# A change to a kernel

A Trainium2 kernel in raw Bass. Each change is traced through the code before it is run; then its result is given, and at the end why.

## The inputs

From the reference program:

~~~python
D_MODEL = 1024
BATCH = 1
SEQ = 256
DEPTH = 2
N_META = 16
D_CONV = 512
CONV_A_WIDTH = 3
DN_HEADS = 4
DN_HEAD_DIM = 128
DN_DIM = DN_HEADS * DN_HEAD_DIM
DN_CONV_WIDTH = 4
DN_CHUNK = 64
D_MIX = D_CONV + DN_DIM
IN_DIM = 3 * D_CONV + 4 * DN_DIM + 2 * DN_HEADS
SWA_HEADS = 16
SWA_KV_HEADS = 4
SWA_HEAD_DIM = 64
SWA_WINDOW = 128
SWA_BLOCK = 128
D_FF = 2816
FFN_CONV_WIDTH = 3
EPS = 1e-6
N_EVEN = (DEPTH + 1) // 2
N_ODD = DEPTH // 2
N_HEADS = 16
HEAD_DIM = D_MODEL // N_HEADS
D_FF_2 = 4 * D_MODEL
N_MIXERS = 2
N_A_LAYERS = (DEPTH + 1) // 2
N_B_LAYERS = DEPTH // 2
NUM_BUCKETS = 32
MAX_DISTANCE = 128
MOBA_BLOCK = 256
MOBA_TOPK = 3
MOBA_Q_CHUNK = 64
DSA_Q_LORA = 256
DSA_KV_LORA = 256
IDX_HEADS = 8
IDX_DIM = 64
DSA_TOPK_MAX = 256
DSA_Q_CHUNK = 128
DSA_IN_DIM = DSA_Q_LORA + DSA_KV_LORA + IDX_DIM + IDX_HEADS
NEG = -1e30
_drawn_inputs = setup_inputs
def setup_inputs(seed=0):
    out = dict(first_inputs(seed))
    for name, value in second_inputs(seed + 1).items():
        if name != "x":
            out[name + "_2"] = value
    return out
def setup_inputs(seed=0):
    import zlib
    import numpy as np
    out = dict(_drawn_inputs(seed))
    spreads = {}
    factors = {'swa_q_norm_w': 5.555,
     'swa_k_norm_w': 5.458,
     'swa_sinks': 8.0,
     'dsa_g_q_2': 3.002,
     'dsa_g_kv_2': 4.969}
    for name, (base, spread) in spreads.items():
        noise = np.random.default_rng([zlib.crc32(name.encode()), seed]).standard_normal(out[name].shape)
        drawn = base * np.exp(spread * noise) if base else spread * noise
        out[name] = __import__('jax').numpy.asarray(drawn.astype(out[name].dtype))
    for name, factor in factors.items():
        out[name] = (out[name] * factor).astype(out[name].dtype)
    return out
~~~

## The kernel

This version passes the check below. Parts that the changes do not touch are left out, as marked.

~~~python
from contextlib import ExitStack
import numpy as np
import concourse.bass as bass
from concourse import mybir
F32 = mybir.dt.float32
F32R = mybir.dt.float32r
ALU = mybir.AluOpType
ACT = mybir.ActivationFunctionType
AX_X = mybir.AxisListType.X
P = 128
D = 1024
KD = D // P
META = 16
SEQ = 256
T = META + SEQ
DFF = 2816
DFF2 = 4096
GATES = DFF // P
# ... lines 19 to 27 left out
LINEARS = (
    ("mix_in", 29, KD, 1, 1), ("mix_out", 8, KD, 1, 1),
    ("up0", 2 * GATES, KD, 1, 1), ("down0", 8, GATES, 2, 1),
    ("swa_in", 12, KD, 1, 1), ("swa_out", 8, KD, 1, 1),
    ("up1", 2 * GATES, KD, 1, 1), ("down1", 8, GATES, 2, 1),
    ("moba_in", 24, KD, 1, 1), ("moba_out", 8, KD, 1, 1),
    ("mlp_up0", DFF2 // P, KD, 1, 1), ("mlp_down0", 8, DFF2 // P, 4, 1),
    ("dsa_in", 6, KD, 1, 1), ("dsa_q", 12, 2, 1, 4), ("dsa_k", 8, 2, 1, 4), ("dsa_v", 2, KD, 1, 1),
    ("dsa_out", 8, KD, 1, 1),
    ("mlp_up1", DFF2 // P, KD, 1, 1), ("mlp_down1", 8, DFF2 // P, 4, 1),
# ... lines 38 to 59 left out
class Linear:
    def __init__(self, name, tiles, chunks, per_tile, per_piece, piece0, tile0):
        self.name, self.tiles, self.chunks = name, tiles, chunks
        self.per_tile, self.per_piece = per_tile, per_piece
        self.piece0, self.tile0 = piece0, tile0
# ... lines 65 to 72 left out
    return out, piece
LIN, NPIECES = plan()
WIDTHS = [lin.width for lin in LIN.values() for _ in range(lin.pieces)]
IN_UP = 3
def build(nc, x_t, weights, params_d, consts_d, rel_scratch, out_t):
    ctx = ExitStack()
    with ctx:
        sems = {}
        def S(name):
            if name not in sems:
                sems[name] = ctx.enter_context(nc.semaphore(name))
            return sems[name]
        base = (nc.sbuf_base + 31) // 32 * 32
        words = (nc.sbuf_usable_end - base) // 4 // 8 * 8
        ctx.enter_context(nc.sbuf_tensor("slab", [P, words], F32))
        top, where = [0], {}
        def place(at, name, shape, dt=F32):
            n = 1
            for s in shape[1:]:
                n *= s
            assert at + n <= words, (name, at + n, words)
            return nc.alloc_sbuf_tensor_at(name, shape, dt, offset=base + 4 * at), at + (n + 7) // 8 * 8
        def sb(name, shape, dt=F32):
            at = top[0]
            t, top[0] = place(at, name, shape, dt)
            where[t.name] = at
            return t
        raw = sb("raw", [P, RING, SLOT])
        w_hi = sb("w_hi", [P, RING, SLOT], F32R)
        w_lo = sb("w_lo", [P, RING, SLOT], F32R)
        h = sb("h", [P, KD, T])
        x_hi = sb("x_hi", [P, KD, T], F32R)
        x_lo = sb("x_lo", [P, KD, T], F32R)
        y_hi = sb("y_hi", [P, KD, T], F32R)
        y_lo = sb("y_lo", [P, KD, T], F32R)
        prm = sb("prm", [P, NPARAM])
        cst = sb("cst", [P, NCONST])
        rstd = sb("rstd", [P, T])
        std = sb("std", [P, T])
        sq = sb("sq", [P, T])
        acc = sb("acc", [P, T])
        eps = sb("eps", [P, 2])
        gb = sb("gb", [P, 2, IN_UP + T])
        cb = sb("cb", [P, 2, T])
        sg = sb("sg", [P, 2, T])
        vr = sb("vr", [P, 2, T])
        av = sb("av", [P, 2, T])
        small = sb("small", [P, 64])
        relv = sb("relv", [HEADS, VLEN])
        u_at = top[0]
        u_end = words
        a2, _ = place(u_at, "a2", [P, GATES, 2, T], F32R)
        m2, _ = place(u_at, "m2", [P, DFF2 // P, 2, SEQ], F32R)
        x2, _ = place(where[x_hi.name], "x2", [P, 2, KD, T], F32R)
        def U(specs, at):
            out = []
            for name, shape in specs:
                t, at = place(at, name, shape)
                out.append(t)
            assert at <= u_end, (specs[-1][0], at, u_end)
            return out
        def sb_alias(name, shape, over):
            return place(where[over.name], name, shape)[0]
        def C(name, n=P):
            a, w = CONST_AT[name]
            return cst[0:n, a:a + w]
        def prm_col(name, j=0, n=P):
            a = PARAM_AT[name][0] + j
            return prm[0:n, a:a + 1] if isinstance(a, int) else prm[0:n, bass.ds(a, 1)]
        bank = [ctx.enter_context(nc.psum_tensor(f"bank{i}", [P, 512], F32)) for i in range(8)]
        ident = C("ident")
        block = ctx.enter_context(nc.Block())
        landed = [S(f"landed{i}") for i in range(RING)]
        hi_ready = S("hi_ready")
        lo_ready = S("lo_ready")
        piece_used = S("piece_used")
        evac_done = S("evac_done")
        x_hi_ready, x_lo_ready = S("x_hi_ready"), S("x_lo_ready")
        y_hi_ready, y_lo_ready = S("y_hi_ready"), S("y_lo_ready")
        a_ready, a_hi_ready, a_lo_ready = S("a_ready"), S("a_hi_ready"), S("a_lo_ready")
        acc_done, ms_done, std_done, rstd_done = (S("acc_done"), S("ms_done"), S("std_done"),
                                                  S("rstd_done"))
        loaded = S("loaded")
        part_loaded = [S(f"part_loaded{i}") for i in range(KD // 2)]
        eps_set = S("eps_set")
        dve_own, act_own, pool_own = S("dve_own"), S("act_own"), S("pool_own")
        out_done = S("out_done")
        NORMS = {"mix_in": 0, "up0": 1, "swa_in": 2, "up1": 3, "moba_in": 4, "mlp_up0": 5,
                 "dsa_in": 6, "mlp_up1": 7, "final": 8}
        Y0 = {"mix_out": 0, "swa_out": 8, "moba_out": 16, "dsa_q": 24, "dsa_out": 28}
        A0 = {"down0": 0, "down1": GATES, "mlp_down0": 2 * GATES,
              "mlp_down1": 2 * GATES + DFF2 // P}
        PAIR0 = {"up0": 0, "up1": GATES}
        PART0 = {"dsa_q": 0, "dsa_k": 9}
        ACT0 = {"up0": 0, "up1": GATES, "mlp_up0": 2 * GATES, "mlp_up1": 2 * GATES + DFF2 // P}
        NORM_W = {"mix_in": ("attn_w", 0), "up0": ("ffn_w", 0), "swa_in": ("attn_w", 8),
                  "up1": ("ffn_w", 8), "moba_in": ("ln_attn", 0), "mlp_up0": ("ln_mlp", 0),
                  "dsa_in": ("ln_attn", 8), "mlp_up1": ("ln_mlp", 8)}
        RESID = {"mix_out": "up0", "down0": "swa_in", "swa_out": "up1", "down1": "moba_in",
                 "moba_out": "mlp_up0", "mlp_down0": "dsa_in", "dsa_out": "mlp_up1",
                 "mlp_down1": "final"}
        ORDER = [name for name, *_ in LINEARS]
# ... lines 175 to 181 stand in the diff
            if name == "swa_out" or (name == "up1" and t % 2 == 0):
                return META - LAG, SEQ + LAG
            return (META, SEQ) if name in SECOND or name in ("up1", "down1") else (0, T)
        def inputs(name, c, t=0):
            a, n = cols(name, t)
            if name in NORMS:
                return x_hi[:, c, a:a + n], x_lo[:, c, a:a + n]
            if name in ("down0", "down1"):
                return a2[:, c, 0, a:a + n], a2[:, c, 1, a:a + n]
            if name in ("mlp_down0", "mlp_down1"):
                return m2[:, c, 0, :], m2[:, c, 1, :]
            if name == "dsa_k":
                c += 2
            return y_hi[:, c, a:a + n], y_lo[:, c, a:a + n]
        def both_parts(name, c):
            if name in NORMS:
                return x2[:, :, c, META:T]
            return a2[:, c, :, META:T] if name == "down1" else m2[:, c, :, :]
        def at_piece(g, i=0, step=0):
            assert step % RING == 0
            return g % RING, g // RING + 1 + i * (step // RING)
        fin = sb_alias("fin", [P, KD, SEQ], y_hi)
        last_sq = sb_alias("last_sq", [P, SEQ], cb)
        f_std, f_rec = small[:, 0:2], small[:, 2:4]
        F_GROUPS = ((0, 3), (3, 3), (6, 1), (7, 1))
        def act_round(act, g, i=0, step=RING):
            if g >= END_PIECE:
                return
            slot, turn = at_piece(g, i, step)
            act.wait_ge(landed[slot], 16 * (g // RING + 1) + i * (16 * step // RING))
            if g >= RING:
                act.wait_ge(piece_used, g - RING + 1 + i * step)
            nc.scalar.activation(w_hi[:, slot, 0:WIDTHS[g]], raw[:, slot, 0:WIDTHS[g]],
                                 ACT.Copy).then_inc(hi_ready, 1)
        def dve_rest(dve, g, i=0, step=RING):
            if g >= END_PIECE:
                return
            slot, _ = at_piece(g, i, step)
            dve.wait_ge(hi_ready, g + 1 + i * step)
            nc.vector.tensor_tensor(w_lo[:, slot, 0:WIDTHS[g]], raw[:, slot, 0:WIDTHS[g]],
                                    w_hi[:, slot, 0:WIDTHS[g]].bitcast(F32),
                                    ALU.subtract).then_inc(lo_ready, 1)
        def wait_tile(eng, lin, t, i=0, step=0):
            if lin.per_piece > 1 and t % lin.per_piece < lin.per_piece - 1:
                inner = PART0[lin.name] + t // lin.per_piece * (lin.per_piece - 1) + t % lin.per_piece + 1
                eng.wait_ge(S("part_done"), inner)
                return
            pieces = (t // lin.per_piece + 1) * lin.per_tile
            eng.wait_ge(piece_used, lin.piece0 + pieces + i * (step * lin.per_tile // lin.per_piece))
        def tile_bank(lin, t):
            if lin is LIN["mix_in"] and t >= Q0:
                return bank[t % 2]
            if lin in (LIN["swa_in"], LIN["moba_in"]):
                return bank[(lin.tile0 + t) % 2]
            return bank[(lin.tile0 + t) % BANKS]
        def pe_tile(pe, lin, t, i=0, step=0, ready=None, part=None):
            a, n = cols(lin.name, t)
            out = tile_bank(lin, t)[:, 0:n]
            pair = tile_bank(lin, t)[:, 0:2 * n] if merged(lin, t) else None
            part = part or (0, lin.chunks)
            if part[0] == 0 and lin.tile0 + t >= BANKS:
                two = lin in (LIN["swa_in"], LIN["moba_in"]) or (lin is LIN["mix_in"] and t >= Q0)
                behind = 2 if two else BANKS
                pe.wait_ge(evac_done, lin.tile0 + t - behind + 1 + i * step)
            for q in range(lin.per_tile):
# ... lines 247 to 250 left out
                for c in range(max(0, part[0] - q * k), min(k, part[1] - q * k)):
# ... lines 252 to 258 left out
                    if merged(lin, t):
# ... lines 260 to 268 left out
        def norm_sum(pe, name):
            k = NORMS[name]
            a, n = (META, SEQ) if name in SECOND or name == "final" else (0, T)
# ... lines 272 to 274 left out
        def pe_linear(pe, name, tiles=None):
# ... lines 276 to 288 left out
            for t in range(begun):
                pe_tile(pe, lin, t, ready=ready if t == 0 else None, part=(chunk, KD))
            for t in range(begun, min(4, tiles)):
                pe_tile(pe, lin, t, ready=ready if t == 0 else None)
                if t == 0 and name in NORMS:
                    norm_sum(pe, name)
            rounds = tiles // 4 - 1
            if lin.per_piece == 1 and rounds > 0:
                with pe.Fori(0, rounds) as i:
                    for t in range(4):
                        pe_tile(pe, lin, 4 + t, i, 4)
                rest = range(4 * (rounds + 1), tiles)
            else:
                rest = range(4, tiles)
            for t in rest:
                pe_tile(pe, lin, t)
        def act_std(act, name):
            k = NORMS[name]
            n = SEQ if name in SECOND or name == "final" else T
            act.wait_ge(ms_done, k + 1)
            nc.scalar.activation(std[:, 0:n], bank[4][:, 0:n], ACT.Sqrt, bias=eps[:, 0:1],
                                 scale=1.0 / D).then_inc(std_done, 1)
        def dve_rstd(dve, name):
            k = NORMS[name]
            n = SEQ if name in SECOND or name == "final" else T
            dve.wait_ge(std_done, k + 1)
            nc.vector.reciprocal(rstd[:, 0:n], std[:, 0:n]).then_inc(rstd_done, 1)
            dve.wait_ge(rstd_done, k + 1)
        def norm_w(name, c):
            p, j = NORM_W[name]
            return prm_col(p, j + c)
        def act_x_hi(act, name, c):
            nc.scalar.activation(x_hi[:, c, :], h[:, c, :], ACT.Copy,
                                 scale=norm_w(name, c)).then_inc(x_hi_ready, 1)
        def dve_x_lo(dve, name, c):
            dve.wait_ge(x_hi_ready, 8 * NORMS[name] + c + 1)
            nc.vector.scalar_tensor_tensor(out=x_lo[:, c, :], in0=h[:, c, :], scalar=norm_w(name, c),
                                           in1=x_hi[:, c, :].bitcast(F32), op0=ALU.mult,
                                           op1=ALU.subtract).then_inc(x_lo_ready, 1)
        pool_count = [0]
        def pool_link(pool, ins):
            pool_count[0] += 1
            ins.then_inc(pool_own, 1)
            pool.wait_ge(pool_own, pool_count[0])
        def pool_squares(pool, c, last):
            if c == 0:
                ins = nc.gpsimd.tensor_tensor(acc[:], h[:, c, :], h[:, c, :], ALU.mult)
            else:
                pool_link(pool, nc.gpsimd.tensor_tensor(sq[:], h[:, c, :], h[:, c, :], ALU.mult))
                ins = nc.gpsimd.tensor_tensor(acc[:], acc[:], sq[:], ALU.add)
            if c == last:
                ins.then_inc(acc_done, 1)
            else:
                pool_link(pool, ins)
        dve_count, act_count = [0], [0]
        def dve_link(dve, ins):
            dve_count[0] += 1
            ins.then_inc(dve_own, 1)
            dve.wait_ge(dve_own, dve_count[0])
        def act_link(act, ins):
            act_count[0] += 1
            ins.then_inc(act_own, 1)
            act.wait_ge(act_own, act_count[0])
        def dve_resid(dve, name):
            lin = LIN[name]
            nxt = RESID[name]
            a, n = cols(name)
            for t in range(lin.tiles):
                short = lin.per_tile == 1
                if not short:
# ... lines 359 to 367 stand in the diff
                    dve_rest(dve, lin.piece0 + t + AHEAD)
                if t and nxt != "final":
                    dve_x_lo(dve, nxt, t - 1)
            if nxt != "final":
                dve_x_lo(dve, nxt, lin.tiles - 1)
            if lin.per_tile == 1:
                dve_rest(dve, lin.piece0 + lin.tiles - 1 + AHEAD)
        def act_resid(act, name):
            lin = LIN[name]
            for t in range(lin.tiles):
                if lin.per_tile > 1 or t == 0:
                    for q in range(lin.per_tile):
                        act_round(act, lin.piece0 + t * lin.per_tile + q + AHEAD)
                act.wait_ge(evac_done, lin.tile0 + t + 1)
                if RESID[name] != "final":
                    act_x_hi(act, RESID[name], t)
                else:
                    if t == KD - 1:
                        nc.scalar.activation(last_sq[:], h[:, t, META:T], ACT.Square).then_inc(S("last_squared"), 1)
                    nc.scalar.activation(fin[:, t, :], h[:, t, META:T], ACT.Copy,
                                         scale=prm_col("final", t)).then_inc(S("fin_scaled"), 1)
                if lin.per_tile == 1 and t < lin.tiles - 1:
                    act_round(act, lin.piece0 + t + 1 + AHEAD)
        def pool_resid(pool, name):
            lin = LIN[name]
            for t in range(lin.tiles - (RESID[name] == "final")):
                pool.wait_ge(evac_done, lin.tile0 + t + 1)
                pool_squares(pool, t, lin.tiles - 1 - (RESID[name] == "final"))
# ... lines 396 to 408 left out
        def dve_gated(dve, name):
            lin = LIN[name]
            p0 = PAIR0[name]
            a0 = ACT0[name]
            c0 = cols(name, 1)[0]
            def product(j, i):
                dve.wait_ge(S("silu_done"), p0 + j + 1 + 2 * i)
                dve.wait_ge(evac_done, lin.tile0 + 2 * j + 2 + 4 * i)
                nc.vector.tensor_tensor(av[:, j % 2, c0:], sg[:, j % 2, c0:], vr[:, j % 2, c0:],
# ... lines 418 to 423 left out
            def slot_a(j, i):
# ... lines 425 to 431 left out
                nc.vector.tensor_tensor(gb[:, j % 2, IN_UP + g0:], tile_bank(lin, 2 * j)[:, 0:n], rstd[:, g0:],
                                        ALU.mult).then_inc(evac_done, 1)
            def slot_b(j, i):
# ... lines 435 to 437 left out
                nc.vector.scalar_tensor_tensor(out=cb[:, j % 2, c0:], in0=g[:, IN_UP - 1 + c0:IN_UP - 1 + T],
                                               scalar=conv_w(name, 1, j + 2 * i), in1=cb[:, j % 2, c0:],
                                               op0=ALU.mult, op1=ALU.add).then_inc(S("tap2_done"), 1)
                wait_tile(dve, lin, 2 * j + 1, i, 4)
                nc.vector.tensor_tensor(vr[:, j % 2, c0:], tile_bank(lin, 2 * j + 1)[:, 0:T - c0], rstd[:, c0:],
                                        ALU.mult).then_inc(evac_done, 1)
                dve.wait_ge(S("tap2_done"), p0 + j + 1 + 2 * i)
                nc.vector.scalar_tensor_tensor(out=cb[:, j % 2, c0:], in0=g[:, IN_UP - 2 + c0:IN_UP - 2 + T],
                                               scalar=conv_w(name, 0, j + 2 * i), in1=cb[:, j % 2, c0:],
                                               op0=ALU.mult, op1=ALU.add).then_inc(S("conv_done"), 1)
# ... lines 448 to 452 left out
        def act_gated(act, name):
            lin = LIN[name]
            p0 = PAIR0[name]
            a0 = ACT0[name]
            c0 = cols(name, 1)[0]
            def high(j, i):
                act.wait_ge(a_ready, p0 + j + 1 + 2 * i)
                nc.scalar.activation(a2[:, j + 2 * i, 0, c0:], av[:, j % 2, c0:],
                                     ACT.Copy).then_inc(a_hi_ready, 1)
# ... lines 462 to 467 left out
            def slot_b(j, i):
                act_round(act, lin.piece0 + 2 * j + 1 + AHEAD, i, 4)
                act.wait_ge(evac_done, lin.tile0 + 2 * j + 1 + 4 * i)
                nc.scalar.activation(cb[:, j % 2, c0:], gb[:, j % 2, IN_UP + c0:], ACT.Copy,
# ... lines 472 to 474 left out
            def silu(j, i):
                act.wait_ge(S("conv_done"), p0 + j + 1 + 2 * i)
                nc.scalar.activation(sg[:, j % 2, c0:], cb[:, j % 2, c0:],
# ... lines 478 to 492 left out
        state, _ = place(xm_at, "state", [P, 2, 4, P])
        oT = place(where[y_hi.name] + 4 * T, "oT", [P, 4, T])[0]
        rr, at = place(where[y_lo.name] + 4 * T, "rr", [P, 512])
        vn, _ = place(at, "vn", [P, 512])
# ... lines 497 to 546 left out
        def dve_mix(dve, name):
# ... lines 548 to 550 left out
            def evict(t, dst, n=P):
                wait_tile(dve, lin, t)
                nc.vector.tensor_tensor(dst, tile_bank(lin, t)[0:n, 0:T], rstd[0:n, :],
# ... lines 554 to 558 left out
            def conv(u, between=None):
                g = gb[:, u % 2, :]
                dve.wait_ge(S("mix_tap3"), u + 1)
                for tap, done in ((2, S("mix_tap2")), (1, S("mix_tap1")), (0, S("mix_conv"))):
                    nc.vector.scalar_tensor_tensor(
                        out=cb[:, u % 2, :], in0=g[:, tap:tap + T], scalar=dn_w(tap, u),
                        in1=cb[:, u % 2, :], op0=ALU.mult, op1=ALU.add).then_inc(done, 1)
# ... lines 566 to 574 left out
            def gate_in(j):
                evict(GLU0 + 3 * j, vr[:, 0, :])
            def gate_val(j):
                evict(GLU0 + 3 * j + 1, vr[:, 1, :])
            def gate_conv(j):
                dve.wait_ge(S("glu_tap"), j + 1)
                for tap in (1, 0):
                    dve_link(dve, nc.vector.scalar_tensor_tensor(
                        out=cb[:, j % 2, :], in0=gb[:, j % 2, 1 + tap:1 + tap + T],
                        scalar=prm_col("conv_a", tap * 4 + j), in1=cb[:, j % 2, :],
                        op0=ALU.mult, op1=ALU.add))
            def gate_out(j):
                t = GLU0 + 3 * j + 2
                evict(t, sg[:, 0, :])
                dve.wait_ge(evac_done, lin.tile0 + t + 1)
                nc.vector.tensor_tensor(av[:, j % 2, :], cb[:, j % 2, :], sg[:, 0, :],
# ... lines 591 to 606 left out
            def x_next(level, n):
# ... lines 608 to 610 left out
                if n and level < 7:
# ... lines 612 to 615 left out
                    for r in HALVES:
                        x = quarter(xt_of(n)[r, 0:w], level, r.start // 64, 1)
                        ins = nc.vector.tensor_tensor(x, x, packed_half(INV[n][r, 0:2 * c], level, r.start // 64),
# ... lines 619 to 632 left out
            def q_turned(n):
# ... lines 634 to 637 left out
                dve_link(dve, nc.vector.scalar_tensor_tensor(
# ... lines 639 to 643 left out
            def state_of(n):
# ... lines 645 to 647 left out
                for hd in range(4):
# ... lines 649 to 651 left out
                    else:
                        ins = nc.vector.scalar_tensor_tensor(
                            out=state[:, n, hd, :], in0=state[:, n - 1, hd, :], scalar=glast[:, n, hd:hd + 1],
                            in1=SU[:, hs], op0=ALU.mult, op1=ALU.add)
                ins.then_inc(S("state_ready"), 1)
            def residual(n):
# ... lines 658 to 660 left out
                for hd in range(4):
                    hs = slice(hd * P, (hd + 1) * P)
                    ins = nc.vector.scalar_tensor_tensor(
                        out=rr[0:c, hs], in0=KS[0:c, hs], scalar=negc[0:c, n, hd:hd + 1],
                        in1=bv[0:c, n, hs], op0=ALU.mult, op1=ALU.add)
# ... lines 666 to 683 left out
            def o_low(n):
                t0, c = CH[n]
                dve.wait_ge(*((S("on_hi"), n + 1) if n < 2 else (y_hi_ready, Y0["mix_out"] + 8)))
                ins = nc.vector.tensor_tensor(y_lo[:, 4:8, t0:t0 + c], zs[:, :, t0:t0 + c],
# ... lines 688 to 702 left out
            dve.wait_ge(evac_done, lin.tile0 + BA + 1)
            nc.vector.tensor_scalar(g3[0:4, :], braw[0:4, :], prm_col("dt_bias", 0, 4), 0.0, ALU.add,
# ... lines 705 to 711 left out
            nc.vector.tensor_tensor(relv[:], bank[7][0:HEADS, 0:VLEN], C("future", HEADS),
                                    ALU.add).then_inc(S("rel_ready"), 1)
# ... lines 714 to 719 left out
            dve_link(dve, nc.vector.tensor_tensor(g3[0:4, :], g3[0:4, :], g2[0:4, :], ALU.add))
            dve_link(dve, nc.vector.tensor_scalar(g3[0:4, :], g3[0:4, :], small[0:4, 0:1], -1.0,
                                                  ALU.mult, ALU.mult))
            for t0, c in CH:
                nc.vector.tensor_tensor_scan(ba[0:4, t0:t0 + c], C("ones", 4)[:, 0:1].to_broadcast([4, c]),
                                             g3[0:4, t0:t0 + c], 0.0, ALU.mult,
                                             ALU.add).then_inc(S("rows_ready"), 1)
# ... lines 727 to 821 left out
        def act_mix(act, name):
# ... lines 823 to 825 left out
            def tap3(u):
                act.wait_ge(evac_done, lin.tile0 + CONV_TILES[u] + 1)
                if u > 1:
                    act.wait_ge(S("mix_silu"), u - 1)
                nc.scalar.activation(cb[:, u % 2, :], gb[:, u % 2, IN_UP:], ACT.Copy,
                                     scale=dn_w(3, u)).then_inc(S("mix_tap3"), 1)
            def silu(u):
                f = CONV_ROWS[u]
                act.wait_ge(S("mix_conv"), u + 1)
                nc.scalar.activation(qkv[:, f, :], cb[:, u % 2, :], ACT.Silu).then_inc(S("mix_silu"), 1)
            def glu_tap(j):
# ... lines 837 to 839 left out
                nc.scalar.activation(cb[:, j % 2, :], gb[:, j % 2, IN_UP:], ACT.Copy,
                                     scale=prm_col("conv_a", 8 + j)).then_inc(S("glu_tap"), 1)
            def rows(dst, banks, n, count, factor):
                c = CH[n][1]
                act.wait_ge(S("rows_done"), count)
                for hd in range(4):
                    hs = slice(hd * P, (hd + 1) * P)
                    ins = nc.scalar.activation(dst[0:c, n, hs], banks[n][0:c, hs], ACT.Copy,
                                               scale=cexp[0:c, n, factor + hd:factor + hd + 1])
                ins.then_inc(S("rows_read"), 1)
            def x_rows(n):
                c = CH[n][1]
                act.wait_ge(p_done[n], 1)
                nc.scalar.activation(xm_of(n)[0:c, 0:4 * c], INV[n][0:c, 0:4 * c],
                                     ACT.Copy).then_inc(p_ready[n], 1)
            def p_copy(level, n):
                c = CH[n][1]
                act.wait_ge(p_done[n], level)
                if n:
                    if level < 7:
                        for r in HALVES:
                            ins = nc.scalar.activation(quarter(p_of(n)[r, 0:4 * c], level, r.start // 64, 0),
                                                       packed_half(INV[n][r, 0:2 * c], level, r.start // 64), ACT.Copy)
                    else:
                        ins = nc.scalar.activation(half(p_of(n)[64:128, 0:4 * c], 7, 0),
                                                   packed(INV[n][64:128, 0:2 * c], 7), ACT.Copy)
                    ins.then_inc(p_ready[n], 1)
                    return
                nc.scalar.activation(half(p_of(n)[0:c, 0:4 * c], level, 0), packed(INV[n][0:c, 0:2 * c], level),
                                     ACT.Copy).then_inc(p_ready[n], 1)
# ... lines 870 to 876 left out
            def new_values(n):
# ... lines 878 to 881 left out
                nc.scalar.activation(vn[0:c, :], VN[0:c, :], ACT.Copy).then_inc(S("vn_ready"), 1)
            def outputs(n):
# ... lines 884 to 886 left out
                nc.scalar.activation(oT[:, :, t0:t0 + c], o, ACT.Copy).then_inc(S("o_ready"), 1)
# ... lines 888 to 910 left out
            act.wait_ge(evac_done, lin.tile0 + BA + 1)
# ... lines 912 to 922 left out
            act_link(act, nc.scalar.activation(colsb[0:META, 0, :], cols_ps[0:META, 0, 0:4], ACT.Copy))
            act_link(act, nc.scalar.activation(colsb[:, 1:3, :], cols_ps[:, 1:3, 0:4], ACT.Copy))
# ... lines 925 to 951 left out
            for k in range(4):
                act.wait_ge(evac_done, lin.tile0 + Z_TILES[k] + 1)
# ... lines 954 to 1015 left out
            for n, (t0, c) in enumerate(CH):
                act.wait_ge(S("on_out"), n + 1)
                nc.scalar.activation(y_hi[:, 4:8, t0:t0 + c], zs[:, :, t0:t0 + c], ACT.Copy).then_inc(
                    *((S("on_hi"), 1) if n < 2 else (y_hi_ready, 4)))
        def y_high(act, name, c, y, count, a=0, n=T):
            act.wait_ge(S("y_ready"), count)
            nc.scalar.activation(y_hi[:, c, a:a + n], y, ACT.Copy).then_inc(y_hi_ready, 1)
        def pool_mix(pool, name):
# ... lines 1024 to 1034 left out
            def glu(j):
                pool.wait_ge(evac_done, LIN[name].tile0 + GLU0 + 3 * j + 2)
                nc.gpsimd.tensor_tensor(gb[:, j % 2, IN_UP:], vr[:, 0, :], vr[:, 1, :],
# ... lines 1038 to 1086 left out
        def pe_mix(pe, name):
# ... lines 1088 to 1249 left out
            pe.wait_ge(evac_done, lin.tile0 + 9)
# ... lines 1251 to 1358 left out
            pe.wait_ge(evac_done, lin.tile0 + GLU0 + 11)
# ... lines 1360 to 1363 left out
        class Pairs:
            def __init__(self, name, y, wa, wb, first, extra, q, k, v, bias_a, bias_b, scale, tiles,
# ... lines 1366 to 1375 left out
                self.s = {k: S(f"pair_{k}") for k, _ in signals}
                self.before = {k: paired.get(k, 0) for k, _ in signals}
# ... lines 1378 to 1427 left out
        def pair_reduce(dve, at, p):
            for j in range(2):
# ... lines 1430 to 1437 left out
                for (x, c0, w), src, bias in zip(at.parts(), (0, at.wa), (at.bias_a(u), at.bias_b(u))):
                    nc.vector.tensor_tensor_reduce(
                        out=at.slot(u)[:, c0:c0 + w], in0=at.score_bank(u)[:, src:src + w], in1=bias,
                        scale=at.scale(u, x), scalar=GONE if at.extra else -GONE, op0=ALU.add,
# ... lines 1442 to 1468 left out
        def pair_low(dve, at, p):
            dve.wait_ge(y_hi_ready, Y0[at.y] + p + 1)
            nc.vector.tensor_tensor(y_lo[:, p, META:T], at.out(p)[:, 0:SEQ],
# ... lines 1472 to 1484 left out
        def pair_copies(act, at, p):
            for j in range(2):
                at.wait(act, "turned", 2 * p + j + 1)
                nc.scalar.activation(at.pt[:, p % 2, j, :], TURN_BANKS[j][:, 0:3 * P],
                                     ACT.Copy).then_inc(at.s["pt"], 1)
        def pair_high(act, at, p):
            at.wait(act, "o", p + 1)
            nc.scalar.activation(y_hi[:, p, META:T], at.out(p)[:, 0:SEQ], ACT.Copy).then_inc(y_hi_ready, 1)
# ... lines 1493 to 1512 left out
        SWA0 = LIN["swa_in"].tile0
# ... lines 1514 to 1517 left out
        def dve_swa(dve, name):
            lin = LIN[name]
            def tile(t):
                wait_tile(dve, lin, t)
                nc.vector.tensor_tensor(qs[:, SWA_AT[t], :], tile_bank(lin, t)[:, 0:T], rstd[:],
# ... lines 1523 to 1551 left out
            def meta_scores():
                dve.wait_ge(S("meta_pe"), 1)
                dve.wait_ge(S("rq_ready"), HEADS)
                dve_link(dve, nc.vector.tensor_tensor(
                    heads, META_IN[0:META, 0:256].rearrange("p (u k) -> p u k", k=META),
                    rqm[:].unsqueeze(2).to_broadcast([META, HEADS, META]), ALU.mult))
                dve_link(dve, nc.vector.tensor_reduce(mst[:, 0, :], heads, AX_X, ALU.max))
                sinks = prm[0:META, PARAM_AT["sinks"][0]:PARAM_AT["sinks"][0] + HEADS]
                dve_link(dve, nc.vector.tensor_tensor(mst[:, 0, :], mst[:, 0, :], sinks, ALU.max))
# ... lines 1561 to 1563 left out
            def meta_norm():
                dve.wait_ge(S("meta_act"), 2)
                dve_link(dve, nc.vector.tensor_reduce(mst[:, 2, :], heads, AX_X, ALU.add))
                dve_link(dve, nc.vector.tensor_tensor(mst[:, 2, :], mst[:, 2, :], mst[:, 1, :], ALU.add))
                dve_link(dve, nc.vector.reciprocal(mst[:, 3, :], mst[:, 2, :]))
# ... lines 1569 to 1592 left out
        def act_swa(act, name):
            lin = LIN[name]
            def squares_mean(t):
                act.wait_ge(S("rq_sum"), t + 1)
                nc.scalar.activation(msm[:, 2 * t:2 * t + 2], bank[7][0:META, 64 + 2 * t:66 + 2 * t], ACT.Copy,
                                     bias=EPS, scale=1.0 / HD).then_inc(S("ms_ready"), 1)
                nc.scalar.activation(msv[:, 4 * t:4 * t + 4], bank[7][:, 4 * t:4 * t + 4], ACT.Copy, bias=EPS,
# ... lines 1600 to 1611 left out
            nc.scalar.activation(vrow[:].rearrange("p c v -> p (c v)"), bank[6][:],
                                 ACT.Copy).then_inc(S("swa_act"), 1)
            act.wait_ge(S("swa_pe"), 5)
            act.wait_ge(S("swa_zeroed"), 5)
            for j in range(2):
                nc.scalar.activation(vmbd[HD * j:HD * j + META, :, HD * j:HD * (j + 1)],
                                     bank[5][HD * j:HD * j + META, 0:2 * P].rearrange("p (f v) -> p f v", f=2)[
                                         :, :, HD * j:HD * (j + 1)], ACT.Copy).then_inc(S("swa_act"), 1)
            act_round(act, lin.piece0 + 5 + AHEAD)
            for p in range(SWA_STEPS):
                if p:
                    pair_copies(act, swa, p - 1)
                    act.wait_ge(S("firsts_turned"), p)
                    nc.scalar.activation(ptx[:, (p - 1) % 2, :], bank[7][:, 2 * P:4 * P],
                                         ACT.Copy).then_inc(S("firsts_copied"), 1)
# ... lines 1627 to 1643 left out
                if p == 7:
                    act.wait_ge(S("meta_pe"), 2)
                    nc.scalar.activation(ptm[:], META_OUT[:, 0:P], ACT.Copy).then_inc(S("meta_act"), 1)
                    act.wait_ge(S("meta_pe"), 3)
                    nc.scalar.activation(y_hi[:, :, 0:META],
                                         META_OUT[:, P:2 * P].rearrange("p (t q) -> p t q", q=META),
                                         ACT.Copy).then_inc(S("meta_act"), 1)
# ... lines 1651 to 1781 left out
        qm, vrow_m, sm_m, pt_m, st_m = U([
            ("qm", [P, 24, SEQ]), ("vrow_m", [P, 2, D]), ("sm_m", [P, 4, 3 * P]),
# ... lines 1784 to 1793 left out
        def load_bias(act, dst, u0, n, done):
            act.dma_start(dst[:, u0:u0 + n, :], bass.AP(rel_scratch.tensor, P - 1 + u0 * P * VLEN,
                                                        [[VLEN - 1, P], [P * VLEN, n], [1, 2 * P]])
                          ).then_inc(done, 16)
        def dve_moba(dve, name):
            lin = LIN[name]
            def tile(t):
                wait_tile(dve, lin, t)
                dst, n = qm[:, 8 * (t % 3) + t // 3, :], SEQ
                if t % 3 == 0:
                    nc.vector.scalar_tensor_tensor(out=dst, in0=tile_bank(lin, t)[:, 0:n],
                                                   scalar=HD ** -0.5, in1=rstd[:, 0:n], op0=ALU.mult,
                                                   op1=ALU.mult).then_inc(evac_done, 1)
                else:
                    nc.vector.tensor_tensor(dst, tile_bank(lin, t)[:, 0:n], rstd[:, 0:n],
# ... lines 1809 to 1832 left out
        def act_moba(act, name):
# ... lines 1834 to 1840 left out
            for p in range(HEADS // 2):
# ... lines 1842 to 1846 left out
                nc.scalar.activation(vrow_m[:, :, p * P:(p + 1) * P],
                                     bank[7][:, 0:SEQ].rearrange("p (c k) -> p c k", c=2),
                                     ACT.Copy).then_inc(S("mv_ready"), 1)
# ... lines 1850 to 1857 left out
        def pe_moba(pe, name):
            lin = LIN[name]
            out = LIN["moba_out"]
            def value_turn(p):
                pe.wait_ge(evac_done, lin.tile0 + 3 * p + 3)
# ... lines 1863 to 1869 left out
                pe.wait_ge(y_lo_ready, Y0["moba_out"] + c + 1)
            pe_linear(pe, name, 3)
            for p in range(HEADS // 2):
                t = 3 * p + 3
                pe.wait_ge(evac_done, lin.tile0 + 3 * p + 2)
                pair_scores(pe, moba, p)
                value_turn(p)
                if t < lin.tiles:
                    pe_tile(pe, lin, t)
                    pe_tile(pe, lin, t + 1)
                    pair_turn(pe, moba, p)
                    pe_tile(pe, lin, t + 2)
                    pe.wait_ge(S("mv_ready"), p + 1)
                    pair_values(pe, moba, p)
                else:
                    pe_tile(pe, out, 0, ready=early, part=(0, MOBA_EARLY))
                    moba.wait(pe, "max", 2 * HEADS)
                    pe_tile(pe, out, 1, part=(0, MOBA_EARLY))
                    pair_turn(pe, moba, p)
                    pe_tile(pe, out, 2, part=(0, 4))
                    pe.wait_ge(S("mv_ready"), p + 1)
                    pair_values(pe, moba, p)
                    pe_tile(pe, out, 2, part=(4, MOBA_EARLY))
        def mlp_rounds(eng, lin, slot):
            for t in range(4):
                slot(t, 0)
            with eng.Fori(0, lin.tiles // 4 - 1) as i:
                for t in range(4, 8):
# ... lines 1898 to 1903 stand in the diff
                                        m2[:, t + 4 * i, 0, :].bitcast(F32),
                                        ALU.subtract).then_inc(a_lo_ready, 1)
            def slot(t, i):
# ... lines 1907 to 1930 stand in the diff
                                     ACT.Square).then_inc(a_hi_ready, 1)
            mlp_rounds(act, lin, slot)
            squares(lin.tiles - 1, 0)
        (ds_, qq, kk, vrow_d, bias_d, sm_d, pt_d, st_d) = U([
            ("ds_", [P, 6, SEQ]), ("qq", [P, 12, SEQ]), ("kk", [P, 8, SEQ]), ("vrow_d", [P, 2, D]),
            ("bias_d", [P, HEADS, 2 * P]), ("sm_d", [P, 6, 3 * P]), ("pt_d", [P, 2, 2, 3 * P]),
            ("st_d", [P, HEADS, 8])], u_at)
        sm_at = u_at + 26 * SEQ + 2 * D + HEADS * 2 * P
        sqd, _ = place(sm_at + 18 * P, "sqd", [P, 4, SEQ])
        rl, _ = place(sm_at, "rl", [P, 4, 3 * P])
        score = sb_alias("score", [P, 3 * P], vr)
        pick = place(where[av.name], "pick", [P, 3 * P], F32R)[0]
        ident_r = place(where[sg.name], "ident_r", [P, P], F32R)[0]
        head_w = small[:, 8:24]
        top8 = small[:, 24:40]
        c_std, c_rec = small[:, 40:44], small[:, 44:48]
        DSA_EARLY = 5
        dsa = Pairs(
            "dsa", "dsa_out", 2 * P, P, 0, 0,
            lambda p, r, g: qq[r, p, P * g:P * (g + 1)],
            lambda p, r, g: kk[r, p, 0:P * (g + 1)],
            lambda p, j, chunk: vrow_d[:, chunk, (2 * p + j) * HD:(2 * p + j + 1) * HD],
            lambda u: bias_d[:, u, :], lambda u: bias_d[:, u, P:2 * P], lambda u, x: -1.0,
            (sm_d, pt_d, st_d), 6, ((bank[0], bank[1]), (bank[2], bank[3])), (bank[6], bank[7]), True)
        def dve_dsa(dve, name):
            lin, q, k, v = LIN[name], LIN["dsa_q"], LIN["dsa_k"], LIN["dsa_v"]
            def reciprocals(g):
                dve.wait_ge(S("c_std_ready"), g + 1)
                nc.vector.reciprocal(c_rec[:, 2 * g:2 * g + 2],
                                     c_std[:, 2 * g:2 * g + 2]).then_inc(S("c_rec_ready"), 1)
            def normed(g):
                dve.wait_ge(S("c_spread"), g + 1)
                for f in (2 * g, 2 * g + 1):
                    nc.vector.scalar_tensor_tensor(
                        out=ds_[:, f, :], in0=ds_[:, f, :], scalar=prm_col("g_kv" if g else "g_q", f % 2),
                        in1=bank[5 - g][:, 0:SEQ], op0=ALU.mult, op1=ALU.mult).then_inc(S("c_ready"), 1)
# ... lines 1967 to 1973 left out
            for t in range(6):
# ... lines 1975 to 1978 left out
                nc.vector.tensor_tensor(ds_[:, t, :], tile_bank(lin, t)[:, 0:SEQ], rstd[:, 0:SEQ],
# ... lines 1980 to 1982 left out
                if t == 4:
                    dve.wait_ge(evac_done, lin.tile0 + 2)
# ... lines 1985 to 1988 left out
            for t in range(4):
                wait_tile(dve, q, t)
                nc.vector.tensor_copy(qq[:, 8 + t, :], tile_bank(q, t)[:, 0:SEQ]).then_inc(evac_done, 1)
# ... lines 1992 to 1999 left out
            for hd in range(8):
                dve.wait_ge(S("relu_done"), hd + 1)
                for x, (c0, w, w0) in enumerate(groups):
# ... lines 2003 to 2005 left out
                    nc.vector.scalar_tensor_tensor(
                        out=score[:, c0:c0 + w], in0=rl[:, hd % 4, c0:c0 + w],
                        scalar=head_w[:, w0 + hd:w0 + hd + 1], in1=prev, op0=ALU.mult,
                        op1=ALU.add).then_inc(S("score_done"), 1)
            dve_rest(dve, v.piece0)
            for r in range(TOPK // 8):
                if r == 0:
                    dve_rest(dve, v.piece0 + 1)
                for x, (c0, w, _) in enumerate(groups):
# ... lines 2015 to 2019 left out
                for x, (c0, w, _) in enumerate(groups):
# ... lines 2021 to 2037 left out
        def act_dsa(act, name):
# ... lines 2039 to 2043 left out
            def high(g):
                for f in (2 * g, 2 * g + 1):
                    act.wait_ge(S("c_ready"), f + 1)
                    nc.scalar.activation(y_hi[:, f, META:T], ds_[:, f, :], ACT.Copy).then_inc(y_hi_ready, 1)
            def keep(lin, t, dst, scale=1.0):
                wait_tile(act, lin, t)
                nc.scalar.activation(dst, tile_bank(lin, t)[:, 0:SEQ], ACT.Copy,
# ... lines 2051 to 2074 left out
            act.wait_ge(evac_done, q.tile0 + 4)
# ... lines 2076 to 2094 left out
            for b in range(4):
                ins = nc.scalar.activation(vrow_d[:, b // 2, 512 * (b % 2):512 * (b % 2 + 1)], bank[4 + b][:],
                                           ACT.Copy)
# ... lines 2098 to 2106 left out
        def pool_dsa(pool, name):
            lin = LIN[name]
            for f in range(4):
                pool.wait_ge(evac_done, lin.tile0 + f + 1)
                nc.gpsimd.tensor_tensor(sqd[:, f, :], ds_[:, f, :], ds_[:, f, :],
                                        ALU.mult).then_inc(S("sqd_ready"), 1)
        def pe_dsa(pe, name):
# ... lines 2114 to 2152 left out
            pe.wait_ge(evac_done, lin.tile0 + 6)
# ... lines 2154 to 2160 left out
            pe.wait_ge(evac_done, q.tile0 + 4)
# ... lines 2162 to 2192 left out
            pe.wait_ge(evac_done, k.tile0 + 8)
# ... lines 2194 to 2197 left out
            pe.wait_ge(evac_done, v.tile0 + 2)
# ... lines 2199 to 2216 left out
        def dve_final(dve):
            dve.wait_ge(std_done, NORMS["final"] + 1)
            nc.vector.reciprocal(f_rec, f_std).then_inc(rstd_done, 1)
            dve.wait_ge(S("fin_scaled"), KD)
            dve.wait_ge(S("f_spread"), 1)
            for c, n in F_GROUPS:
                nc.vector.tensor_tensor(fin[:, c:c + n, :], fin[:, c:c + n, :],
                                        bank[6][:, 0:SEQ].unsqueeze(1).to_broadcast([P, n, SEQ]),
# ... lines 2225 to 2241 left out
        for nm in ORDER:
# ... lines 2243 to 2252 left out
            elif nm in ("mlp_up0", "mlp_up1"):
# ... lines 2254 to 2261 left out
        def _(sp):
# ... lines 2263 to 2268 left out
            for name in ORDER:
                lin = LIN[name]
                g = lin.piece0
                if lin is LIN["mix_in"]:
                    load(lin, g)
                    for c in range(0, KD, 2):
# ... lines 2275 to 2305 left out
        def _(act):
# ... lines 2307 to 2309 left out
            for c in range(KD):
# ... lines 2311 to 2314 left out
            for c in range(KD):
# ... lines 2316 to 2320 left out
        def _(dve):
# ... lines 2322 to 2326 left out
            for c in range(KD):
# ... lines 2328 to 2331 left out
            dve.wait_ge(S("x_squared"), KD)
            dve_link(dve, nc.vector.tensor_tensor(sqb[:, 0:4, :], sqb[:, 0:4, :], sqb[:, 4:8, :], ALU.add))
            dve_link(dve, nc.vector.tensor_tensor(sqb[:, 0:2, :], sqb[:, 0:2, :], sqb[:, 2:4, :], ALU.add))
            nc.vector.tensor_tensor(acc[:], sqb[:, 0, :], sqb[:, 1, :], ALU.add).then_inc(acc_done, 1)
# ... lines 2336 to 2340 left out
        def _(pe):
# ... lines 2342 to 2345 left out
        def _(pool):
            for name in ORDER:
                SECTIONS["pool"][name](pool, name)
def rel_bucket(dist):
# ... lines 2350 to 2353 left out
    return np.where(dist < exact, dist, np.minimum(large, BUCKETS - 1))
def constants():
# ... lines 2356 to 2383 left out
    put("future", np.broadcast_to(np.where(dist < 0, NEG, 0.0)[None, :], (HEADS, VLEN)))
    for name, q0, n in (("swa1", META + P, T), ("swa0", META, META + P)):
        rel = q0 + np.arange(P)[:, None] - np.arange(n)[None, :]
        keep = (np.arange(n)[None, :] < META) | ((rel >= 0) & (rel < P))
        put(name, np.where(keep, 0.0, NEG))
    m = np.arange(META)
    put("meta", np.where(m[:, None] >= m[None, :], 0.0, NEG))
    put("causal", np.where(np.arange(2 * P)[None, :] <= P + np.arange(P)[:, None], 0.0, NEG))
    return out
def blocks(w, name):
    lin = LIN[name]
# ... lines 2395 to 2405 left out
def lay_out(a):
# ... lines 2407 to 2430 left out
    qkv_w = a["moba_w_qkv_2"][0].reshape(D, 3, KD, P).transpose(0, 2, 1, 3)
# ... lines 2432 to 2466 left out
    x_t = np.ascontiguousarray(h0.T).reshape(KD, P, T)
    return x_t, weights, prm
def kernel(**inputs):
# ... lines 2470 to 2478 left out
    out = nc.dram_tensor("out", (KD, P, SEQ), F32, kind="ExternalOutput").ap()
    build(nc, ap["x_t"], {k: ap[f"w_{k}"] for k in weights}, ap["prm"], ap["cst"], rel, out)
    r = run_bass_kernel_spmd(nc, [arrays], core_ids=[0])
    return r.results[0]["out"].reshape(D, SEQ).T[None]
~~~

## The check

Each version is built for the chip and then run in the instruction-level simulator with its race detector on. The run must end, and the outputs must be finite and agree with the reference within bounds. A version can fail by a data race, a semaphore race, a deadlock, NaN or inf, wrong values, a read of memory that it has not written, or a refusal by the build. The simulator fills memory that was never written with NaN and refuses most reads of bytes that still belong to an earlier tile.

## Change 1, to the kernel above

~~~diff
--- before.py
+++ after.py
@@ -175,7 +175,7 @@
         END_PIECE = LIN[ORDER[-1]].piece0 + LIN[ORDER[-1]].pieces
         SECOND = set(name for name, *_ in LINEARS[8:])
         LAG = 2
-        MERGED = ("down1", "mlp_down0", "mlp_down1")
+        MERGED = ("mlp_up0", "mlp_up1")
         def merged(lin, t):
             return lin.name in MERGED and (lin.name not in RESID or t < lin.tiles - 1)
         def cols(name, t=0):
@@ -359,9 +359,6 @@
                     for q in range(lin.per_tile):
                         dve_rest(dve, lin.piece0 + t * lin.per_tile + q + AHEAD)
                 wait_tile(dve, lin, t)
-                if merged(lin, t):
-                    dve_link(dve, nc.vector.tensor_tensor(h[:, t, a:a + n], tile_bank(lin, t)[:, n:2 * n],
-                                                          h[:, t, a:a + n], ALU.add))
                 nc.vector.tensor_tensor(h[:, t, a:a + n], tile_bank(lin, t)[:, 0:n], h[:, t, a:a + n],
                                         ALU.add).then_inc(evac_done, 1)
                 if short and t < lin.tiles - 1:
@@ -1898,6 +1895,7 @@
                     slot(t, i)
         def dve_mlp(dve, name):
             lin = LIN[name]
+            u0 = ACT0[name] - ACT0["mlp_up0"]
             def low(t, i):
                 dve.wait_ge(a_hi_ready, ACT0[name] + t + 1 + 4 * i)
                 nc.vector.tensor_tensor(m2[:, t + 4 * i, 1, :], av[:, t % 2, 0:SEQ],
@@ -1907,24 +1905,31 @@
                 dve_rest(dve, lin.piece0 + t + AHEAD, i, 4)
                 if t == 0:
                     dve_rstd(dve, name)
-                wait_tile(dve, lin, t, i, 4)
-                nc.vector.scalar_tensor_tensor(out=vr[:, t % 2, 0:SEQ], in0=tile_bank(lin, t)[:, 0:SEQ],
-                                               scalar=0.0, in1=rstd[:, 0:SEQ], op0=ALU.max,
-                                               op1=ALU.mult).then_inc(evac_done, 1)
+                dve.wait_ge(S("half_ready"), u0 + t + 1 + 4 * i)
+                nc.vector.tensor_tensor(cb[:, t % 2, 0:SEQ], tile_bank(lin, t)[:, 0:SEQ], cb[:, t % 2, 0:SEQ],
+                                        ALU.add).then_inc(evac_done, 1)
                 if t:
                     low(t - 1, i)
+                dve.wait_ge(evac_done, lin.tile0 + t + 1 + 4 * i)
+                nc.vector.scalar_tensor_tensor(out=vr[:, t % 2, 0:SEQ], in0=cb[:, t % 2, 0:SEQ],
+                                               scalar=0.0, in1=rstd[:, 0:SEQ], op0=ALU.max,
+                                               op1=ALU.mult).then_inc(S("relu_ready"), 1)
             mlp_rounds(dve, lin, slot)
             low(lin.tiles - 1, 0)
         def act_mlp(act, name):
             lin = LIN[name]
+            u0 = ACT0[name] - ACT0["mlp_up0"]
             def slot(t, i):
                 act_round(act, lin.piece0 + t + AHEAD, i, 4)
                 if t == 0:
                     act_std(act, name)
                 else:
                     squares(t - 1, i)
+                wait_tile(act, lin, t, i, 4)
+                nc.scalar.activation(cb[:, t % 2, 0:SEQ], tile_bank(lin, t)[:, SEQ:2 * SEQ],
+                                     ACT.Copy).then_inc(S("half_ready"), 1)
             def squares(t, i):
-                act.wait_ge(evac_done, lin.tile0 + t + 1 + 4 * i)
+                act.wait_ge(S("relu_ready"), u0 + t + 1 + 4 * i)
                 nc.scalar.activation(av[:, t % 2, 0:SEQ], vr[:, t % 2, 0:SEQ],
                                      ACT.Square).then_inc(S("mlp_sq"), 1)
                 nc.scalar.activation(m2[:, t + 4 * i, 0, :], vr[:, t % 2, 0:SEQ],
~~~

### Trace

1. Hunks in order.
- `MERGED` goes from `("down1", "mlp_down0", "mlp_down1")` to `("mlp_up0", "mlp_up1")`. It steers `pe_tile` (`pair`, `both_parts`).
- `dve_resid` loses the extra add of `tile_bank(lin, t)[:, n:2 * n]` into `h`, with its `dve_link`.
- `dve_mlp` gains `u0`.
- Its slot now waits on `half_ready`, adds the PSUM half to `cb[:, t % 2, 0:SEQ]` (inc `evac_done`), runs `low(t - 1)`, waits for `evac_done`, and then writes `vr` (inc `relu_ready`).
- `act_mlp` gains `u0`, a `wait_tile` and a copy of bank columns SEQ:2*SEQ into `cb` (inc `half_ready`). `squares` now waits on `relu_ready`.

2. Shapes of the merged tile. `SECOND` is `LINEARS[8:]`, which starts at `moba_in` and so includes both `mlp_up` linears. Then `cols` gives (16, 256), `out` is columns 0:256 and `pair` is 0:512, exactly one 2 KiB fp32 bank. Neither name is in `RESID`, so `merged` is true for all 32 tiles, the last included. The consumers read 0:256 and 256:512 on every tile, which agrees.

3. Does `both_parts` give the right operand? For a name in `NORMS` it returns `x2[:, :, c, META:T]`. `x2` sits at the address of `x_hi` with shape [P, 2, KD, T]. `x_hi` takes 8*272 = 2176 words, a multiple of 8, and `x_lo` is placed next, so plane 1 is `x_lo` exactly. Who writes it: `act_x_hi` and `dve_x_lo`, both over all T columns, before the linear. The moving operand is 2*256 = 512 columns, the limit the Trainium skill's TensorE page gives. The matmul lines 252 to 268 and the `ready` lines 276 to 288 are left out; the printed `if merged(lin, t)` branch takes its data from `both_parts`.

4. Are the formerly merged linears complete without the extra add? With `merged` false, `pair` is None and only columns 0:n are produced. `inputs` has branches for `down1` (a2, hi and lo) and for the `mlp_down` pair (m2, hi and lo). `dve_resid` then adds 0:n once to `h` and increments `evac_done`. The removed `dve_link` carried only its own wait, ordering the first add into `h` before the second; with a single add there is nothing left to order. `dve_count` is counted as the program is built, so later waits shift with it.

5. Semaphore arithmetic. `ACT0["mlp_up0"]` = 44 and `ACT0["mlp_up1"]` = 76, so u0 is 0 and 32. Each linear increments `half_ready` and `relu_ready` 32 times. Tile 0 waits for 1. In the loop, t = 4..7 with i = 0..6: t = 5, i = 3 is tile 17 and waits for 5+1+12 = 18. The last, t = 7, i = 6, waits for 32. For `mlp_up1`, tile 0 waits for 33. Each semaphore has one incrementing engine, so no foreign increment can meet a wait.

6. Does ScalarE read the bank after the matmuls? `wait_tile(act, lin, t, i, 4)` with per_piece 1 and per_tile 1 waits for `piece_used` >= piece0 + t + 1 + 4i. That is the wait VectorE had before. The increment is on a left-out line; the skill states that matmuls complete in program order, so the tile's earlier matmuls are covered by the last.

7. Bank conflict: can ScalarE and VectorE, or TensorE, be in one bank at once? VectorE reads 0:256 only after `half_ready` for that tile, so ScalarE's read has finished. TensorE rewrites the bank after `evac_done` of the tile BANKS earlier, incremented by the VectorE add, which itself follows the ScalarE read. The chain ScalarE, VectorE, TensorE is closed by `half_ready` and `evac_done`. The bank used for the norm sum is `bank[4]`. `BANKS` is not printed, but the step-4 loop with a static `tile_bank` needs it to divide 4, leaving banks 0 to 3 at most. The wider write therefore does not reach `bank[4]`.

8. `cb` hazards. Write at tile t by ScalarE into `cb[t % 2]`; the earlier reader is the VectorE max at tile t-2. Before the copy, `squares(t - 1, i)` waited on `relu_ready` >= u0 + t + 4i, which covers tile t-2 with one to spare. For t = 4, i = 0 the call is `squares(3, 0)`, waiting for 4; the copy reuses slot 0 last read at tile 2. Holds.
For t = 0 there is no `squares`; `act_std` waits on `ms_done`, which follows `acc_done`, which follows the previous residual's `evac_done`. VectorE work before that is ordered. For t = 1, `squares(0)` comes first. On VectorE the in-place add follows `half_ready`, and the max waits for `evac_done` >= tile0 + t + 1 + 4i, the add's own increment, so the same-engine read after write that the VectorE page warns about has its semaphore. `last_sq`, aliased on `cb`, is written by ScalarE after its waits on `relu_ready`. Closed.

9. `vr` and `av`. VectorE writes `vr[t % 2]` after `low(t - 2)` in slot t-1, which waited for `a_hi_ready` of tile t-2, the last reader of that slot on ScalarE, a strict FIFO engine. ScalarE rewrites `av[t % 2]` in `squares(t)` after `relu_ready` of t; VectorE issued `low(t - 1)` and `low(t - 2)` before that max. The new order puts `low(t - 1)` earlier than the `relu_ready` increment, so the guard has grown stronger.

10. Deadlock? ScalarE slot t: round for t+AHEAD, squares(t-1), tile t, copy. VectorE slot t: rest for t+AHEAD, `half_ready` t, add, low(t-1), max. `squares(t-1)` needs max(t-1) from VectorE slot t-1; `low(t-1)` needs squares(t-1), which ScalarE issued before the copy VectorE has already awaited. Tile t on TensorE needs pieces converted in earlier slots and the evacuation of an older tile. At slot 0, TensorE does tile 0 and then `norm_sum`; `act_std` waits for that and the copy follows, while VectorE's `dve_rstd` waits only for `act_std`. Last slot: `squares(31)` comes after its copy, and `low(31)` after max(31). No cycle.

11. Legality and values. The ScalarE copy goes PSUM to SBUF fp32; the VectorE add has one PSUM input and one SBUF input; the max has two SBUF inputs starting at partition 0. The sum is the w_hi*x_lo half plus the rest, then max with 0, times `rstd`: the same expression as before. `cb` has 272 columns and 256 are used.

12. Weighing. No fault came out of the printed lines. The riskiest new access is ScalarE's overwrite of `cb[:, t % 2]` against VectorE's max two tiles back; `act.wait_ge(S("relu_ready"), ...)` in `squares(t - 1, i)` orders it. What remains open is the left-out merged matmul and `ready` code for linears in `NORMS`. The forecast is that the version passes.

Verdict before the run: it passes the check (chance of passing: 88 in 100).

### Result

The version read memory that it had not written, or went out of bounds.

~~~text
RuntimeError: Attempt to read data for sbuf tensor x2_73 (id: 31) accessed memory that's potentially conflicting with
  - x_hi_53 (line 94, 
~~~

## Trying a fix

The message refuses a read through `x2_73` (id 31) because its bytes may still belong to `x_hi_53`; "line 94" belongs to `x_hi`, and the text is cut there. The new `MERGED` sends both `mlp_up` linears to `both_parts`, which reads `x2[:, :, c, META:T]`. `x2` covers the right addresses, but `act_x_hi` and `dve_x_lo` write through `x_hi` and `x_lo`, separate tensors: equal addresses do not pass on ownership. `a2` and `m2` are written and read under one name. A repair has to give writers and readers one tensor. Rebinding both names to planes of `x2`, before the engine programs are emitted, covers every later use. Doing so after the printed placements keeps `where[x_hi.name]` on a handle; redirecting only the two writers could leave later chunks with the old owner.

~~~diff
--- before.py
+++ after.py
@@ -2220,4 +2220,5 @@
             nc.scalar.activation(f_std, bank[4][:, 0:2], ACT.Sqrt, bias=eps[:, 0:1],
                                  scale=1.0 / D).then_inc(std_done, 1)
+        x_hi, x_lo = x2[:, 0, :, :], x2[:, 1, :, :]
         def dve_final(dve):
             dve.wait_ge(std_done, NORMS["final"] + 1)
~~~

Both planes are then written and read as `x2`, at the same addresses, shapes and dtype, so the merged read meets its own tensor; space and semaphore counts stay unchanged. The risks are left-out code that takes a slice of `x_hi` before the rebinding or needs a handle after it, and the left-out `ready` code, which likely must wait for both planes before the first merged matmul. The printed `cb` chain holds, so a pass is more likely than not. Chance of passing: 74 in 100.

The patched version passed the check.

The pass confirms that one tensor for both writers and the merged read is enough, and that the sums of the two bank halves agree with the reference within the bounds; the patched version was not run on a chip. Addresses, instructions and waits stay the same, so the patch quiets the ownership check and adds no order. The change and its overlap are kept whole. From the rebinding on, `x_hi` and `x_lo` are views and no longer tensor handles. Redirecting only the two writers would not have left later chunks with the old owner, since they write all eight; the reads through `x_hi` and `x_lo` in `inputs` would then have met bytes written as `x2`. The merged matmul and the `ready` code are left out, so that they wait for both planes rests on the pass and not on printed lines.

## Why change 1 failed

The deciding rule is the check's own: it refuses most reads of bytes that still belong to an earlier tile, and this matmul's read is one of them. Before the change no name in `MERGED` was in `NORMS`, so no merged tile could take that branch of `both_parts`, and the printed lines hold no other read of the alias.

The chip would likely not be harmed, since the bytes are the same under either name. The failing version on a chip: not run.

The trace in hindsight. Step 3 went wrong. It asked "Who writes it" and named the two writers, after showing that "plane 1 is `x_lo` exactly". Equal addresses were taken as enough; the name that each writer uses was not compared with the reader's.

The printed code showed it: the `place(where[x_hi.name], "x2", ...)` line, the two writers, and the old `MERGED`. The check's own text states the rule.

Step 12 then picked the `cb` overwrite as the riskiest new access; the riskiest was the first read of `x2`. The address arithmetic of step 3, the counts of step 5 (44, 76, 32) and the `cb` ordering of step 8 hold on recount.

To carry over. When a change makes a dormant alias such as `x2` live, check that its bytes were last written through that same tensor; matching addresses alone do not satisfy this checker.
